# A change to a kernel

A Trainium2 kernel in Tile. Each change is traced through the code before it is run; then its result is given, and at the end why.

## The inputs

From the reference program:

~~~python
D_MODEL = 1024
BATCH = 1
SEQ = 1024
DEPTH = 1
GRID_W = 64
CTX_LEN = 256
CONV_DIM = 512
CONV_WIDTH = 31
MLSTM_HEADS = 4
MLSTM_HEAD_DIM = 128
MLSTM_DIM = MLSTM_HEADS * MLSTM_HEAD_DIM
MIX_DIM = CONV_DIM + MLSTM_DIM
N_GATES = 2 * 2 * MLSTM_HEADS
Q_OFF = 2 * CONV_DIM
K_OFF = Q_OFF + MLSTM_DIM
V_OFF = K_OFF + MLSTM_DIM
O_OFF = V_OFF + MLSTM_DIM
G_OFF = O_OFF + MLSTM_DIM
IN_DIM = G_OFF + N_GATES
K_SCALE = MLSTM_HEAD_DIM ** -0.5
CHUNK = 64
D_FF = 2816
FFN_CONV_WIDTH = 3
N_MOD = 6
EPS = 1e-6
kernel_name = 'hybrid_conformer_mlstm_prefix_block'
_drawn_inputs = setup_inputs
def setup_inputs(seed: int = 0) -> dict:
    key = jax.random.key(seed)
    ks = jax.random.split(key, 20)
    def nrm(k, shape, std):
        return std * jax.random.normal(k, shape, jnp.float32)
    x = nrm(ks[0], (BATCH, SEQ, D_MODEL), 1.0)
    c = nrm(ks[1], (BATCH, D_MODEL), 1.0)
    ctx = nrm(ks[2], (BATCH, CTX_LEN, D_MODEL), 1.0)
    c_ctx = nrm(ks[3], (D_MODEL,), 1.0)
    w_ada = nrm(ks[4], (DEPTH, D_MODEL, N_MOD * D_MODEL), 0.5 * D_MODEL ** -0.5)
    b_ada = nrm(ks[5], (DEPTH, N_MOD * D_MODEL), 0.02)
    norm_g = 1.0 + nrm(ks[6], (DEPTH, 4, D_MODEL), 0.02)
    w_in = nrm(ks[7], (DEPTH, D_MODEL, IN_DIM), D_MODEL ** -0.5)
    f_bias = jnp.linspace(3.0, 6.0, MLSTM_HEADS, dtype=jnp.float32) + nrm(ks[8], (DEPTH, 2, 1, MLSTM_HEADS), 0.1)
    i_bias = nrm(ks[9], (DEPTH, 2, 1, MLSTM_HEADS), 0.1)
    b_gates = jnp.concatenate([i_bias, f_bias], axis=2).reshape(DEPTH, N_GATES)
    conv_w = nrm(ks[10], (DEPTH, CONV_WIDTH, CONV_DIM), CONV_WIDTH ** -0.5)
    conv_b = nrm(ks[11], (DEPTH, CONV_DIM), 0.02)
    conv_ln_g = 1.0 + nrm(ks[12], (DEPTH, CONV_DIM), 0.02)
    conv_ln_b = nrm(ks[13], (DEPTH, CONV_DIM), 0.02)
    mlstm_norm_g = 1.0 + nrm(ks[14], (DEPTH, MLSTM_DIM), 0.02)
    w_out = nrm(ks[15], (DEPTH, MIX_DIM, D_MODEL), MIX_DIM ** -0.5)
    w_up = nrm(ks[16], (DEPTH, D_MODEL, 2 * D_FF), D_MODEL ** -0.5)
    ffn_conv_w = nrm(ks[17], (DEPTH, FFN_CONV_WIDTH, D_FF), FFN_CONV_WIDTH ** -0.5)
    ffn_conv_b = nrm(ks[18], (DEPTH, D_FF), 0.02)
    w_down = nrm(ks[19], (DEPTH, D_FF, D_MODEL), D_FF ** -0.5)
    return {'x': x, 'c': c, 'ctx': ctx, 'c_ctx': c_ctx, 'w_ada': w_ada, 'b_ada': b_ada,
            'norm_g': norm_g, 'w_in': w_in, 'b_gates': b_gates, 'conv_w': conv_w,
            'conv_b': conv_b, 'conv_ln_g': conv_ln_g, 'conv_ln_b': conv_ln_b,
            'mlstm_norm_g': mlstm_norm_g, 'w_out': w_out, 'w_up': w_up,
            'ffn_conv_w': ffn_conv_w, 'ffn_conv_b': ffn_conv_b, 'w_down': w_down}
def setup_inputs(seed=0):
    import zlib
    import numpy as np
    out = dict(_drawn_inputs(seed))
    spreads = {}
    factors = {'norm_g': 3.256,
     'conv_b': 6.336,
     'conv_ln_g': 8.0,
     'conv_ln_b': 8.0,
     'mlstm_norm_g': 8.0,
     'ffn_conv_b': 8.0}
    for name, (base, spread) in spreads.items():
        noise = np.random.default_rng([zlib.crc32(name.encode()), seed]).standard_normal(out[name].shape)
        drawn = base * np.exp(spread * noise) if base else spread * noise
        out[name] = jnp.asarray(drawn.astype(out[name].dtype))
    for name, factor in factors.items():
        out[name] = (out[name] * factor).astype(out[name].dtype)
    return out
~~~

## The kernel

This version passes the check below.

~~~python
from contextlib import ExitStack, contextmanager
import concourse.bass as bass
import concourse.tile as tile
from concourse import mybir
from concourse.masks import make_identity
from concourse._compat import with_exitstack
F32 = mybir.dt.float32
F32R = mybir.dt.float32r
AF = mybir.ActivationFunctionType
ALU = mybir.AluOpType
P = 128
D = 1024
KT = D // P
NX = 1024
NC = 256
DFF = 2816
NFF = DFF // P
HD = 128
NH = 4
EPS = 1e-6
K_SCALE = HD ** -0.5
CW = 31
W = 64
NS = 308
@with_exitstack
def hybrid_block(ctx: ExitStack, tc: tile.TileContext, x, cx, cc, small, gb, w_ada,
                 wblk, wva, wvb, w_out, w_up, w_down, out):
    nc = tc.nc
    act, dve, pool, pe, sp = nc.scalar, nc.vector, nc.gpsimd, nc.tensor, nc.sync
    ctx.enter_context(tc.manual_schedule(engines={mybir.EngineType.SP}))
    const = ctx.enter_context(tc.tile_pool(name="const", bufs=1))
    s16 = ctx.enter_context(tc.tile_pool(name="s16", bufs=6))
    wp = ctx.enter_context(tc.tile_pool(name="wp", bufs=11))
    rawp = ctx.enter_context(tc.tile_pool(name="rawp", bufs=3))
    t4 = ctx.enter_context(tc.tile_pool(name="t4", bufs=10))
    sm = ctx.enter_context(tc.tile_pool(name="sm", bufs=2))
    mm = ctx.enter_context(tc.tile_pool(name="mm", bufs=4, space=bass.MemoryType.PSUM))
    tp = ctx.enter_context(tc.tile_pool(name="tp", bufs=4, space=bass.MemoryType.PSUM))
    dr = ctx.enter_context(tc.tile_pool(name="dr", bufs=1, space=bass.MemoryType.DRAM))
    def S16(dt=F32):
        return s16.tile([P, 4096], dt, tag="s16", name="s16")
    def WT(n=1024, dt=F32R):
        return wp.tile([P, n], dt, tag="w", name="w")
    def RAW(n=1024):
        return rawp.tile([P, n], F32, tag="raw", name="raw")
    def T4(dt=F32, n=1024):
        return t4.tile([P, n], dt, tag="t4", name="t4")
    def MM():
        return mm.tile([P, 512], F32, tag="mm", name="mm")
    def TP():
        return tp.tile([P, 512], F32, tag="tp", name="tp")
    def H2(n=512):
        return sm.tile([P, 512], F32, tag="h2", name="h2", bufs=8)[:, 0:n]
    def SM(n, tag, p=P, dt=F32, bufs=None):
        return sm.tile([p, n], dt, tag=tag, name=tag, bufs=bufs)
    @contextmanager
    def prio(off):
        save = tc.cur_priority
        tc.cur_priority = save + off
        yield
        tc.cur_priority = save
    ident = const.tile([P, P], F32, name="ident")
    make_identity(nc, ident)
    ones = const.tile([P, P], F32, name="ones")
    pool.memset(ones, 1.0)
    eps = const.tile([P, 1], F32, name="eps")
    pool.memset(eps, EPS)
    zero = const.tile([P, 1], F32, name="zero")
    pool.memset(zero, 0.0)
    mhalf = const.tile([P, 4], F32, name="mhalf")
    pool.memset(mhalf, -0.5)
    tri = []
    for d in range(2):
        m = const.tile([P, P], F32, name=f"tri{d}")
        pool.memset(m, 1.0)
        sgn = 1 if d == 0 else -1
        pool.affine_select(out=m, in_=m, pattern=[[sgn, P]], compare_op=ALU.is_ge, fill=0.0,
                           base=0, channel_multiplier=-sgn)
        tri.append(m)
    sml = const.tile([P, NS], F32, name="sml")
    sp.dma_start(sml, small)
    b_ada = sml[:, 0:48].rearrange("p (c k) -> p c k", k=KT)
    norm_g = sml[:, 48:80].rearrange("p (c k) -> p c k", k=KT)
    conv_b, ln_g, ln_b, hn_g = sml[:, 80:84], sml[:, 84:88], sml[:, 88:92], sml[:, 92:96]
    conv_w = sml[:, 96:220].rearrange("p (j t) -> p j t", t=CW)
    fw = sml[:, 220:286].rearrange("p (f t) -> p f t", t=3)
    fb = sml[:, 286:308]
    def split(raw, n=1024, eng=None):
        hi, lo = WT(n), WT(n)
        act.activation(out=hi, in_=raw, func=AF.Copy)
        (eng or pool).tensor_tensor(out=lo, in0=raw, in1=hi.bitcast(F32), op=ALU.subtract)
        return hi, lo
    def rsqrt_pow(out, v, n, tag, scale=1.0):
        w = SM(n, tag + "w")
        dve.tensor_scalar(out=w, in0=v, scalar1=scale, scalar2=EPS, op0=ALU.mult, op1=ALU.add)
        pool.tensor_tensor(out=out, in0=w, in1=mhalf[:, 0:n], op=ALU.pow)
    def run(g):
        for _ in g:
            pass
    def mm_block(o, w, hi, lo, ks=range(KT)):
        for k in ks:
            pe.matmul(o, w[0][:, k], hi[:, k], start=(k == 0), stop=False)
            pe.matmul(o, w[0][:, k], lo[:, k], start=False, stop=False)
            yield
        for k in ks:
            pe.matmul(o, w[1][:, k], hi[:, k], start=False, stop=(k == KT - 1))
            if k % 2:
                yield
    def load_raw(i):
        r = RAW()
        sp.dma_start(r, wblk[i])
        return r
    def split_blk(r, eng=None):
        hi, lo = split(r, eng=eng)
        return hi.rearrange("p (k n) -> p k n", k=8), lo.rearrange("p (k n) -> p k n", k=8)
    def load_blk(i):
        return split_blk(load_raw(i))
    xT = [S16().rearrange("p (k n) -> p k n", n=NX) for _ in range(2)]
    hT = []
    for hf in range(2):
        hi, lo = S16(F32R), S16(F32R)
        hT.append((hi.rearrange("p (k n) -> p k n", k=8), lo.rearrange("p (k n) -> p k n", k=8)))
    ss = SM(8, "ssx")
    rst = SM(8, "rstx")
    xt = {}
    AB = const.tile([P, 4, 8], F32, name="AB")
    mod = const.tile([P, 2, 6, 8], F32, name="mod")
    b1 = const.tile([P, 8], F32, name="b1")
    b4 = const.tile([P, 8], F32, name="b4")
    dve.tensor_scalar(out=b1, in0=b_ada[:, 1], scalar1=1.0, scalar2=None, op0=ALU.add)
    dve.tensor_scalar(out=b4, in0=b_ada[:, 4], scalar1=1.0, scalar2=None, op0=ALU.add)
    def x_load(hf):
        for t in range(4 * hf, 4 * hf + 4):
            xt[t] = T4()
            sp.dma_start(xt[t], x[t * P:(t + 1) * P, :])
    def x_norm(t):
        junk = hT[1][1][:, 2 * (t % 4):2 * (t % 4) + 2, :]
        act.activation(out=junk, in_=xt[t].rearrange("p (k n) -> p k n", k=2), func=AF.Square, accum_out=ss[:, t:t + 1])
        rsqrt_pow(rst[:, t:t + 1], ss[:, t:t + 1], 1, f"x{t % 2}", 1.0 / D)
        dve.tensor_scalar(out=xt[t], in0=xt[t], scalar1=rst[:, t:t + 1], scalar2=None, op0=ALU.mult)
    def x_transpose(hf):
        for k in range(KT):
            ps = TP()
            for t in range(4):
                pe.transpose(ps[:, t * P:(t + 1) * P], xt[4 * hf + t][:, k * P:(k + 1) * P], ident)
            dst = xT[k // 4][:, k % 4, hf * 512:(hf + 1) * 512]
            act.copy(out=dst, in_=ps)
    def silu_rows(dst, w, eng=None):
        sp.dma_start(dst[0:1, :], cc[w:w + 1, :])
        for hf in range(2):
            ps = TP()
            pe.matmul(ps, ones[0:1, :], dst[0:1, hf * 512:(hf + 1) * 512], start=True, stop=True)
            act.activation(out=dst[:, hf * 512:(hf + 1) * 512], in_=ps, func=AF.Silu)
    def mod_sum(r, s, w, ch, k):
        dve.scalar_tensor_tensor(out=r, in0=r, scalar=1.0, in1=s, op0=ALU.mult, op1=ALU.mult,
                                 accum_out=mod[:, w, ch, k:k + 1])
    def scale_shift(w, ch, A, B, g, ks=slice(0, KT)):
        one = b1 if ch == 0 else b4
        dve.tensor_tensor(out=A[:, ks], in0=mod[:, w, ch + 1, ks], in1=one[:, ks], op=ALU.add)
        dve.tensor_tensor(out=A[:, ks], in0=A[:, ks], in1=g[:, ks], op=ALU.mult)
        dve.tensor_tensor(out=B[:, ks], in0=mod[:, w, ch, ks], in1=b_ada[:, ch, ks], op=ALU.add)
    ada_raw = {}
    def mod_load(k):
        for ch in (1, 0):
            a = WT(1024, F32) if k < 3 else T4()
            sp.dma_start(a, w_ada[ch * KT + k])
            ada_raw[k, ch] = a
    def mod_k(k):
        for ch in (1, 0):
            mod_sum(ada_raw[k, ch], sx, 0, ch, k)
        scale_shift(0, 0, AB[:, 0], AB[:, 2], norm_g[:, 0], slice(k, k + 1))
    def mod_apply(k, hf):
        hi, lo = hT[hf]
        tmp = H2()
        src = xT[k // 4][:, k % 4, hf * 512:(hf + 1) * 512]
        if k >= 6 and hf:
            dve.tensor_scalar(out=tmp, in0=src, scalar1=AB[:, 0, k:k + 1], scalar2=AB[:, 2, k:k + 1], op0=ALU.mult,
                              op1=ALU.add)
            dve.tensor_copy(out=hi[:, k, :], in_=tmp)
        else:
            act.activation(out=tmp, in_=src, func=AF.Identity, scale=AB[:, 0, k:k + 1], bias=AB[:, 2, k:k + 1])
            act.activation(out=hi[:, k, :], in_=tmp, func=AF.Copy)
        (dve if k >= 6 and hf else pool).tensor_tensor(out=lo[:, k, :], in0=tmp, in1=hi[:, k, :].bitcast(F32),
                                                       op=ALU.subtract)
    u = {}
    def glu_evac(j, hf, pg, pa):
        sig = H2()
        act.activation(out=sig, in_=pg, func=AF.Sigmoid)
        dve.tensor_tensor(out=u[j][:, hf * 512:(hf + 1) * 512], in0=pa, in1=sig, op=ALU.mult)
    def conv(j):
        uv = u[j].rearrange("p (r c) -> p r c", c=W)
        act.activation(out=accf[:, j], in_=u[j], func=AF.Identity, scale=conv_w[:, j, 15:16],
                       bias=conv_b[:, j:j + 1])
        for t in range(CW):
            o = t - 15
            if o == 0:
                continue
            lo, hi = max(0, -o), min(W, W - o)
            dst = acc[:, j, :, lo:hi]
            dve.scalar_tensor_tensor(out=dst, in0=uv[:, :, lo + o:hi + o], scalar=conv_w[:, j, t:t + 1],
                                     in1=dst, op0=ALU.mult, op1=ALU.add)
    AB2 = const.tile([P, 2, 8], F32, name="AB2")
    Gt = {}
    def ada_stream(jobs):
        for w, ch, done in jobs:
            s = ada_rows(w)
            for k in range(KT):
                r = RAW()
                sp.dma_start(r, w_ada[ch * KT + k])
                mod_sum(r, s, w, ch, k)
                yield
            if done:
                done()
    rows = {}
    def ada_rows(w):
        if w not in rows:
            rows[w] = T4()
            silu_rows(rows[w], w)
        return rows[w]
    def gate_row(ch, g):
        gc = SM(8, "gcl", bufs=1)
        dve.tensor_tensor(out=gc, in0=mod[:, 0, ch], in1=b_ada[:, ch], op=ALU.add)
        dve.tensor_tensor(out=gc, in0=gc, in1=norm_g[:, g], op=ALU.mult)
        dg = RAW()
        for k in range(KT):
            act.mul(out=dg[:, k * P:(k + 1) * P], in_=ident, mul=gc[:, k:k + 1])
        G = SM(1024, "G", bufs=1)
        for hf in range(2):
            cs = slice(hf * 512, (hf + 1) * 512)
            ps = TP()
            pe.matmul(ps, ones, dg[:, cs], start=True, stop=True)
            act.copy(out=G[:, cs], in_=ps)
        Gt[ch] = G
    ada_g = ada_stream(((1, 1, None), (1, 0, lambda: scale_shift(1, 0, AB[:, 1], AB[:, 3], norm_g[:, 0])),
                        (0, 4, None), (0, 3, lambda: scale_shift(0, 3, AB2[:, 0], AB2[:, 1], norm_g[:, 2])),
                        (0, 2, None)))
    def ada_step(n):
        for _ in range(n):
            next(ada_g, None)
    def ctx_prepare():
        nonlocal hcT
        ct = [T4() for _ in range(2)]
        for t in range(2):
            sp.dma_start(ct[t], cx[t * P:(t + 1) * P, :])
        ssc = SM(2, "ssc")
        rsc = SM(2, "rsc")
        for t in range(2):
            junk = RAW()
            act.activation(out=junk, in_=ct[t], func=AF.Square, accum_out=ssc[:, t:t + 1])
        rsqrt_pow(rsc, ssc, 2, "c", 1.0 / D)
        for t in range(2):
            dve.tensor_scalar(out=ct[t], in0=ct[t], scalar1=rsc[:, t:t + 1], scalar2=None, op0=ALU.mult)
        hcT = S16(F32R).rearrange("p (w k n) -> p w k n", w=2, k=8)
        for k2 in range(4):
            ps = TP()
            for kk in range(2):
                for t in range(2):
                    pe.transpose(ps[:, kk * 256 + t * P:kk * 256 + (t + 1) * P],
                                 ct[t][:, (2 * k2 + kk) * P:(2 * k2 + kk + 1) * P], ident)
            tmp = H2()
            for kk in range(2):
                k = 2 * k2 + kk
                dve.tensor_scalar(out=tmp[:, kk * 256:(kk + 1) * 256], in0=ps[:, kk * 256:(kk + 1) * 256],
                                  scalar1=AB[:, 1, k:k + 1], scalar2=AB[:, 3, k:k + 1], op0=ALU.mult, op1=ALU.add)
            hi, lo = hcT[:, 0, 2 * k2:2 * k2 + 2, :], hcT[:, 1, 2 * k2:2 * k2 + 2, :]
            tv = tmp.rearrange("p (k n) -> p k n", k=2)
            act.activation(out=hi, in_=tv, func=AF.Copy)
            dve.tensor_tensor(out=lo, in0=tv, in1=hi.bitcast(F32), op=ALU.subtract)
    hcT = None
    acc = accf = None
    def load_pair(j):
        raws = load_raw(2 * j), load_raw(2 * j + 1)
        return split_blk(raws[0]), split_blk(raws[1])
    def v_split(pas):
        n = 256 + 16 * pas
        wv = wvb if pas else wva
        pieces = []
        for (k0, k1) in ((0, 3), (3, 6), (6, 8)) if pas else ((0, 4), (4, 8)):
            r = RAW()
            c = (k1 - k0) * n
            sp.dma_start(r[:, 0:c], wv[:, k0 * n:k1 * n])
            hi, lo = WT(), WT()
            act.activation(out=hi[:, 0:c], in_=r[:, 0:c], func=AF.Copy)
            pool.tensor_tensor(out=lo[:, 0:c], in0=r[:, 0:c], in1=hi[:, 0:c].bitcast(F32), op=ALU.subtract)
            for k in range(k0, k1):
                s = slice((k - k0) * n, (k - k0 + 1) * n)
                pieces.append((hi[:, s], lo[:, s]))
        return pieces
    def glu0(j, k):
        for hf in range(2):
            hi, lo = hT[hf]
            for q in range(2):
                run(mm_block(ps0[j, hf][q], wg[j][q], hi, lo, (k,)))
    ET = mybir.EngineType
    wg = {}
    ps0 = {}
    with tc.manual_schedule(engines={ET.SP, ET.Pool, ET.PE, ET.DVE, ET.Activation}):
        sx = SM(1024, "G", bufs=1)
        rows[0] = sx
        silu_rows(sx, 0)
        x_load(0)
        mod_load(0)
        raws = load_raw(0), load_raw(1)
        x_load(1)
        mod_load(1)
        mod_load(2)
        for t in range(4):
            x_norm(t)
        x_transpose(0)
        mod_k(0)
        wg[0] = split_blk(raws[0], dve), split_blk(raws[1], dve)
        mod_apply(0, 0)
        for t in range(4, 8):
            x_norm(t)
        x_transpose(1)
        raws = load_raw(2), load_raw(3)
        for k in range(3, KT):
            mod_load(k)
        mod_apply(0, 1)
        for hf in range(2):
            ps0[0, hf] = MM(), MM()
        glu0(0, 0)
        for hf in range(2):
            ps0[1, hf] = TP(), TP()
        late = {3: (0, 1), 4: (2, 3), 5: (4,), 6: (5, 6), 7: (7,)}
        for k in range(1, KT):
            mod_k(k)
            mod_apply(k, 0)
            mod_apply(k, 1)
            glu0(0, k)
            if k == 2:
                wg[1] = split_blk(raws[0]), split_blk(raws[1])
            for kk in late.get(k, ()):
                glu0(1, kk)
        nxt_w = load_pair(2)
    for j in range(2):
        u[j] = T4()
        for hf in range(2):
            glu_evac(j, hf, *ps0[j, hf])
    acc = S16().rearrange("p (j r c) -> p j r c", j=4, c=W)
    accf = acc.rearrange("p j r c -> p j (r c)")
    vw = None
    with prio(100000):
        conv(0)
        conv(1)
    for j in range(2, 4):
        (wgl, wa), nxt_w = nxt_w, None
        if j < 3:
            nxt_w = load_pair(j + 1)
        else:
            vw = v_split(1)
        ada_step(8)
        u[j] = T4()
        for hf in range(2):
            hi, lo = hT[hf]
            pg, pa = MM(), MM()
            for q, w in ((pg, wgl), (pa, wa)):
                run(mm_block(q, w, hi, lo))
            glu_evac(j, hf, pg, pa)
        with prio(100000):
            conv(j)
    vx = {}
    vc = T4(F32, 8 * 129).rearrange("p (c h n) -> p c h n", c=2, h=NH)
    pool.memset(vc[:, :, :, 128:129], 1.0)
    gIF = H2(320).rearrange("p (y n) -> p y n", y=2)
    pool.memset(gIF, 0.0)
    gt = H2()
    gx = gt[:, 0:256].rearrange("p (y n) -> p y n", y=2)
    sp.dma_start(gx, gb.partition_broadcast(P))
    def gcols(t):
        st = 72 if t < 2 else 62
        return gIF[:, :, t:t + 2 * st].rearrange("p y (d e) -> p y d e", d=2)[:, :, :, 0:31:10]
    def gcol(d, h, c):
        return h * 10 + 2 + c if d == 0 else 64 + h * 10 + (c if c >= 0 else 10 + c)
    def hslice(t):
        if t < 2:
            return hcT[:, 0, :, t * P:(t + 1) * P], hcT[:, 1, :, t * P:(t + 1) * P]
        t -= 2
        hi, lo = hT[t // 4]
        s = slice((t % 4) * P, (t % 4 + 1) * P)
        return hi[:, :, s], lo[:, :, s]
    def vpass(pas, pieces):
        n = 256 + 16 * pas
        for h in (2 * pas, 2 * pas + 1):
            if h in vx:
                continue
            vx[h] = WT(8 * 129, F32).rearrange("p (c n) -> p c n", n=129)
            pool.memset(vx[h][:, :, 128:129], 1.0)
        for i, t in enumerate((2, 3, 4, 5, 6, 7, 8, 9, 0, 1)):
            if pas and i == 5:
                ctx_prepare()
            hi, lo = hslice(t)
            ps = MM()
            for k in range(KT):
                yield
                w = pieces[k]
                o = ps[:, 0:n]
                pe.matmul(o, hi[:, k], w[0], start=(k == 0), stop=False)
                pe.matmul(o, hi[:, k], w[1], start=False, stop=False)
                pe.matmul(o, lo[:, k], w[0], start=False, stop=(k == KT - 1))
            for h2 in range(2):
                h = 2 * pas + h2
                dst = vc[:, t, h, 0:128] if t < 2 else vx[h][:, t - 2, 0:128]
                act.copy(out=dst, in_=ps[:, h2 * 128:(h2 + 1) * 128])
            if pas:
                gv = ps[:, 256:272].rearrange("p (d y h) -> p d y h", d=2, y=2)
                dve.tensor_copy(out=gcols(t), in_=gv.rearrange("p d y h -> p y d h"))
    Rd = dr.tile([2, 40, P], F32, name="Rd")
    G128 = lambda n: const.tile([P, P], F32, name=n)
    ccol, ecol, wcol, thr, dec = (G128(n) for n in ("ccol", "ecol", "wcol", "thr", "dec"))
    def gates():
        gt2 = H2()
        dve.tensor_tensor(out=gx, in0=gIF[:, :, 0:P], in1=gx, op=ALU.add)
        gi, xf = gx[:, 0], gx[:, 1]
        ax = gt[:, 256:384]
        act.activation(out=ax, in_=xf, func=AF.Abs)
        act.activation(out=ax, in_=ax, func=AF.Exp, scale=-1.0)
        u1 = gt[:, 384:512]
        dve.tensor_scalar(out=u1, in0=ax, scalar1=1.0, scalar2=None, op0=ALU.add)
        dve.scalar_tensor_tensor(out=ax, in0=u1, scalar=-1.0, in1=ax, op0=ALU.add, op1=ALU.subtract)
        act.activation(out=u1, in_=u1, func=AF.Ln)
        dve.scalar_tensor_tensor(out=xf, in0=xf, scalar=0.0, in1=ax, op0=ALU.min, op1=ALU.add)
        dve.tensor_tensor(out=xf, in0=xf, in1=u1, op=ALU.subtract)
        yield
        yield
        ps = TP()
        for d in range(2):
            pe.matmul(ps[:, d * 64:(d + 1) * 64], tri[d], xf[:, d * 64:(d + 1) * 64], start=True, stop=True)
        pe.matmul(ps[0:1, 128:256], ones[:, 0:1], xf, start=True, stop=True)
        for d in range(2):
            dve.tensor_scalar(out=tri[d], in0=tri[d], scalar1=2e30, scalar2=-1e30, op0=ALU.mult, op1=ALU.add)
        bS = ax
        dve.tensor_copy(out=bS, in_=ps[:, 0:P])
        row = H2()[0:1, :]
        bl, ml, mo, mi = (row[:, n * P:(n + 1) * P] for n in range(4))
        dve.tensor_copy(out=bl, in_=ps[0:1, P:2 * P])
        dve.tensor_tensor(out=ccol, in0=gi, in1=bS, op=ALU.subtract)
        yield
        ps = TP()
        pe.transpose(ps[:, 0:P], ccol, ident)
        cT = u1
        dve.tensor_copy(out=cT, in_=ps[:, 0:P])
        M = gt2[:, 0:P]
        pool.memset(M, 0.0)
        dve.tensor_tensor_scan(out=M[0:40], data0=cT[0:40], data1=cT[0:40], initial=-3e38, op0=ALU.max, op1=ALU.max)
        dve.tensor_tensor_scan(out=M[64:104][:, ::-1], data0=cT[64:104][:, ::-1], data1=cT[64:104][:, ::-1],
                               initial=-3e38, op0=ALU.max, op1=ALU.max)
        sc = SM(4, "gsc", bufs=1)
        def last(dst, src):
            dve.tensor_copy(out=dst[0:64], in_=src[0:64, 127:128])
            dve.tensor_copy(out=dst[64:128], in_=src[64:128, 0:1])
        last(sc[:, 0:1], M)
        yield
        pe.transpose(ps[0:1, P:2 * P], sc[:, 0:1], ident)
        dve.tensor_copy(out=ml, in_=ps[0:1, P:2 * P])
        dve.memset(row[:, 2 * P:4 * P], 0.0)
        for h in range(NH):
            a = slice(h * 10, h * 10 + 10)
            dve.tensor_tensor_scan(out=mo[:, a], data0=ml[:, a], data1=bl[:, a], initial=0.0, op0=ALU.max, op1=ALU.add)
            a = slice(64 + h * 10, 64 + h * 10 + 10)
            dve.tensor_tensor_scan(out=mo[:, a][:, ::-1], data0=ml[:, a][:, ::-1], data1=bl[:, a][:, ::-1],
                                   initial=0.0, op0=ALU.max, op1=ALU.add)
        hc = lambda r, o: r[:, o:o + 40].rearrange("p (h c) -> p h c", h=NH)
        dve.tensor_copy(out=hc(mi, 0)[:, :, 1:10], in_=hc(mo, 0)[:, :, 0:9])
        dve.tensor_copy(out=hc(mi, 64)[:, :, 0:9], in_=hc(mo, 64)[:, :, 1:10])
        yield
        ps = TP()
        pe.matmul(ps[:, 0:1], mi, ones[0:1, 0:1], start=True, stop=True)
        mic = sc[:, 1:2]
        dve.tensor_copy(out=mic, in_=ps[:, 0:1])
        R, Wr = M, gt2[:, P:2 * P]
        dve.tensor_scalar(out=R, in0=M, scalar1=mic, scalar2=-1.0, op0=ALU.max, op1=ALU.mult)
        last(sc[:, 2:3], R)
        act.activation(out=Wr, in_=R, func=AF.Exp, bias=mic)
        eT = cT
        act.activation(out=eT, in_=cT, func=AF.Exp, bias=sc[:, 2:3])
        for d in range(2):
            sp.dma_start(Rd[d], R[64 * d:64 * d + 40])
        last(sc[:, 3:4], Wr)
        db = gi
        dve.tensor_copy(out=db, in_=sc[:, 3:4].to_broadcast((P, P)))
        pe.transpose(ps[:, 0:P], Wr, ident)
        pe.transpose(ps[:, P:2 * P], eT, ident)
        pe.transpose(ps[:, 2 * P:3 * P], R, ident)
        pe.matmul(ps[:, 3 * P:4 * P], db, ident, start=True, stop=True)
        dve.tensor_copy(out=wcol, in_=ps[:, 0:P])
        dve.tensor_copy(out=ecol, in_=ps[:, P:2 * P])
        dve.tensor_tensor(out=thr, in0=ps[:, 2 * P:3 * P], in1=bS, op=ALU.subtract)
        act.activation(out=thr, in_=thr, func=AF.Exp)
        dve.tensor_copy(out=dec, in_=ps[:, 3 * P:4 * P])
    def weave(a, b, ra, rb):
        live = [True, True]
        while live[0] or live[1]:
            for i, (g, r) in enumerate(((a, ra), (b, rb))):
                for _ in range(r):
                    if live[i] and next(g, StopIteration) is StopIteration:
                        live[i] = False
    ada_step(3)
    for _ in vpass(1, vw):
        pass
    vw = v_split(0)
    ada_step(3)
    for h in range(2):
        vx[h] = WT(8 * 129, F32).rearrange("p (c n) -> p c n", n=129)
        pool.memset(vx[h][:, :, 128:129], 1.0)
    order = [8, 12, 9, 10, 11, 13, 14, 15, 16, 17, 18, 19]
    ahead = {8: load_blk(8)}
    weave(vpass(0, vw), gates(), 12, 1)
    def proj(i, evac):
        w = ahead.pop(i)
        n = order.index(i) + 1
        if n < len(order):
            ahead[order[n]] = load_blk(order[n])
        ada_step(3)
        for hf in range(2):
            hi, lo = hT[hf]
            ps = MM()
            yield from mm_block(ps, w, hi, lo)
            evac(hf, ps)
        return w
    kT = [T4() for _ in range(NH)]
    C0 = WT(8 * 129, F32).rearrange("p (h d n) -> p h d n", h=NH, d=2)
    kTc = {}
    def project_k(h):
        def ek(hf, ps):
            act.activation(out=kT[h][:, hf * 512:(hf + 1) * 512], in_=ps, func=AF.Copy, scale=K_SCALE)
        w = yield from proj(8 + h, ek)
        ps = MM()
        yield from mm_block(ps[:, 0:256], w, hcT[:, 0], hcT[:, 1])
        kTc[h] = H2(256)
        act.activation(out=kTc[h], in_=ps[:, 0:256], func=AF.Copy, scale=K_SCALE)
    def upd(kw, v, cprev, decay, dst):
        ps = TP()
        pe.matmul(ps[:, 0:129], kw, v, start=True, stop=True)
        if cprev is None:
            dve.tensor_copy(out=dst, in_=ps[:, 0:129])
        else:
            dve.scalar_tensor_tensor(out=dst, in0=cprev, scalar=decay, in1=ps[:, 0:129], op0=ALU.mult, op1=ALU.add)
    def kscaled(src, n, t0, d, h):
        kw = H2(n * P)
        dve.tensor_tensor(out=kw.rearrange("p (t e) -> p t e", t=n), in0=src.rearrange("p (t e) -> p t e", t=n),
                          in1=ecol[:, gcol(d, h, t0):gcol(d, h, t0) + n].unsqueeze(2).to_broadcast((P, n, P)),
                          op=ALU.mult)
        return kw
    def ctx_state(h):
        ps = TP()
        for t in range(2):
            pe.transpose(ps[:, t * P:(t + 1) * P], kTc[h][:, t * P:(t + 1) * P], ident)
            yield
        for d, (a, b) in ((0, (0, 1)), (1, (1, 0))):
            kw = kscaled(ps[:, 0:256], 2, -2, d, h)
            yield
            upd(kw[:, a * P:(a + 1) * P], vc[:, a, h, :], None, None, C0[:, h, d])
            yield
            upd(kw[:, b * P:(b + 1) * P], vc[:, b, h, :], C0[:, h, d], dec[:, gcol(d, h, b - 2):gcol(d, h, b - 2) + 1], C0[:, h, d])
    def project_q(h):
        qT = T4()
        def eq(hf, ps):
            act.copy(out=qT[:, hf * 512:(hf + 1) * 512], in_=ps)
        yield from proj(12 + h, eq)
        qs[h] = qT
    def mlstm_head(h):
        qT = qs[h]
        Dt = []
        for d in range(2):
            r = T4()
            r0 = h * 10 + 2 * (1 - d)
            sp.dma_start(r.rearrange("p (c n) -> p c n", n=P), Rd[d, r0:r0 + 8, :].partition_broadcast(P))
            for c in range(8):
                s = slice(c * P, (c + 1) * P)
                dve.scalar_tensor_tensor(out=r[:, s], in0=r[:, s], scalar=ccol[:, gcol(d, h, c):gcol(d, h, c) + 1],
                                         in1=tri[d], op0=ALU.add, op1=ALU.min)
            act.activation(out=r, in_=r, func=AF.Exp)
            Dt.append(r)
        kw = {}
        for g in range(2):
            ps = TP()
            for t in range(4):
                pe.transpose(ps[:, t * P:(t + 1) * P], kT[h][:, (4 * g + t) * P:(4 * g + t + 1) * P], ident)
                yield
            for d in range(2):
                kw[d, g] = kscaled(ps, 4, 4 * g, d, h)
        Cs = [WT(8 * 129, F32).rearrange("p (c d n) -> p c d n", c=4, d=2) for _ in range(2)]
        def centry(d, c):
            return Cs[c // 4][:, c % 4, d]
        act.copy(out=centry(0, 0), in_=C0[:, h, 0])
        act.copy(out=centry(1, 7), in_=C0[:, h, 1])
        for i in range(7):
            for d in range(2):
                c = i if d == 0 else 7 - i
                nx = c + 1 if d == 0 else c - 1
                upd(kw[d, c // 4][:, (c % 4) * P:(c % 4 + 1) * P], vx[h][:, c, :], centry(d, c),
                    dec[:, gcol(d, h, c):gcol(d, h, c) + 1], centry(d, nx))
                yield
        st = SM(48, "st").rearrange("p (c s) -> p c s", s=6)
        mv = SM(16, "mv").rearrange("p (c s) -> p c s", s=2)
        for g in range(2):
            hh = H2().rearrange("p (c n) -> p c n", n=P)
            s_ps = TP()
            for t in range(4):
                s = slice((4 * g + t) * P, (4 * g + t + 1) * P)
                pe.matmul(s_ps[:, t * P:(t + 1) * P], kT[h][:, s], qT[:, s], start=True, stop=True)
                yield
            for d in range(2):
                p = Dt[d][:, g * 512:(g + 1) * 512]
                dve.tensor_tensor(out=p, in0=s_ps, in1=p, op=ALU.mult)
            for t in range(4):
                if t == 2 and pend and hn is not None:
                    yield from tails()
                c = 4 * g + t
                cs = slice(c * P, (c + 1) * P)
                pv, pc = TP(), TP()
                nv = pv[:, 0:258].rearrange("p (d n) -> p d n", d=2)
                nc_ = pc[:, 0:258].rearrange("p (d n) -> p d n", d=2)
                pe.matmul(pc[:, 0:258], qT[:, cs], Cs[c // 4][:, c % 4].rearrange("p d n -> p (d n)"),
                          start=True, stop=True)
                yield
                for d in range(2):
                    pe.matmul(nv[:, d], Dt[d][:, cs], vx[h][:, c, :], start=True, stop=True)
                    yield
                gc = gcol(0, h, c)
                gs = slice(gc, gc + 63, 62)
                dn = SM(4, "dn")
                rr, rw = dn[:, 0:2], dn[:, 2:4]
                one = lambda v: v[:, :, 128:129].rearrange("p d o -> p (d o)")
                dve.tensor_tensor(out=rr, in0=one(nc_), in1=wcol[:, gs], op=ALU.mult)
                dve.tensor_tensor(out=rr, in0=one(nv), in1=rr, op=ALU.add)
                dve.scalar_tensor_tensor(out=rw, in0=rr, scalar=-1.0, in1=rr, op0=ALU.mult, op1=ALU.max)
                dve.tensor_tensor(out=rr, in0=rw, in1=thr[:, gs], op=ALU.max)
                dve.reciprocal(out=rr, in_=rr)
                dve.tensor_tensor(out=rw, in0=rr, in1=wcol[:, gs], op=ALU.mult)
                act.mul(out=hh[:, t], in_=nv[:, 0, 0:128], mul=rr[:, 0:1])
                for src, w in ((nv[:, 1], rr[:, 1:2]), (nc_[:, 0], rw[:, 0:1]), (nc_[:, 1], rw[:, 1:2])):
                    dve.scalar_tensor_tensor(out=hh[:, t], in0=src[:, 0:128], scalar=w, in1=hh[:, t],
                                             op0=ALU.mult, op1=ALU.add)
                dve.bn_stats(out=st[:, c], in_=hh[:, t])
                dve.bn_aggr(out=mv[:, c], in_=st[:, c])
            pend.append((h, g, hh, mv))
    def head_tail(h, g, hh, mv):
        rs = SM(4, "hrs")
        rsqrt_pow(rs, mv[:, 4 * g:4 * g + 4, 1], 4, "h")
        ps = TP()
        for t in range(4):
            dve.tensor_scalar(out=hh[:, t], in0=hh[:, t], scalar1=mv[:, 4 * g + t, 0:1], scalar2=rs[:, t:t + 1],
                              op0=ALU.subtract, op1=ALU.mult)
        for t in range(4):
            yield
            pe.transpose(ps[:, t * P:(t + 1) * P], hh[:, t], ident)
        dst = hn[:, h, g * 512:(g + 1) * 512]
        if (h, g) in sigs:
            dve.scalar_tensor_tensor(out=dst, in0=ps, scalar=hn_g[:, h:h + 1], in1=sigs[h, g], op0=ALU.mult,
                                     op1=ALU.mult)
        else:
            act.mul(out=dst, in_=ps, mul=hn_g[:, h:h + 1])
            hn_done.add((h, g))
    def tails():
        while pend:
            yield from head_tail(*pend.pop(0))
    hn = None
    pend, sigs, hn_done = [], {}, set()
    def project_o(j):
        def eo(hf, ps):
            sg = H2()
            act.activation(out=sg, in_=ps, func=AF.Sigmoid)
            if (j, hf) in hn_done:
                d = hn[:, j, hf * 512:(hf + 1) * 512]
                dve.tensor_tensor(out=d, in0=d, in1=sg, op=ALU.mult)
            else:
                sigs[j, hf] = sg
        yield from proj(16 + j, eo)
    uf = accf
    def conv_norm():
        for hf in range(2):
            xh = [T4().rearrange("p (t n) -> p t n", n=512) for _ in range(2)]
            mv = SM(8, "cmv").rearrange("p (t s) -> p t s", s=2)
            st = SM(24, "cst").rearrange("p (t s) -> p t s", s=6)
            for t in range(4):
                ps = TP()
                tok = slice((4 * hf + t) * P, (4 * hf + t + 1) * P)
                for j in range(4):
                    pe.transpose(ps[:, j * P:(j + 1) * P], uf[:, j, tok], ident)
                    yield
                dve.bn_stats(out=st[:, t], in_=ps)
                dve.bn_aggr(out=mv[:, t], in_=st[:, t])
                dve.tensor_scalar(out=xh[t // 2][:, t % 2], in0=ps, scalar1=mv[:, t, 0:1], scalar2=None,
                                  op0=ALU.subtract)
            rs = SM(4, "crs")
            rsqrt_pow(rs, mv[:, :, 1], 4, "h")
            for t in range(4):
                dve.tensor_scalar(out=xh[t // 2][:, t % 2], in0=xh[t // 2][:, t % 2], scalar1=rs[:, t:t + 1],
                                  scalar2=None, op0=ALU.mult)
            for j in range(4):
                ps = TP()
                for t in range(4):
                    pe.transpose(ps[:, t * P:(t + 1) * P], xh[t // 2][:, t % 2, j * P:(j + 1) * P], ident)
                    yield
                act.activation(out=uf[:, j, hf * 512:(hf + 1) * 512], in_=ps, func=AF.Silu,
                               scale=ln_g[:, j:j + 1], bias=ln_b[:, j:j + 1])
        conv_done.append(True)
    qs = {}
    conv_done = []
    def seq(*gens):
        for g in gens:
            yield from g
    def ctx_states(*hs):
        for h in hs:
            while h not in kTc:
                yield
            for _ in range(8):
                yield
            yield from ctx_state(h)
    def heads(*hs):
        for h in hs:
            while h not in qs:
                yield
            yield from mlstm_head(h)
            if h == 2:
                yield from conv_norm()
    mix = []
    wo = {0: [], 1: []}
    wo_ps = {}
    x1d = dr.tile([NX, D], F32, name="x1d")
    ssy = const.tile([P, 8, 2], F32, name="ssy")
    def mix_split(ks):
        for hf in range(2):
            if len(mix) < 2:
                mix.append(tuple(S16(F32R).rearrange("p (k n) -> p k n", k=8) for _ in range(2)))
            hi, lo = mix[hf]
            s = slice(hf * 512, (hf + 1) * 512)
            for k in ks:
                src = uf[:, k, s] if k < 4 else hn[:, k - 4, s]
                act.activation(out=hi[:, k], in_=src, func=AF.Copy)
                dve.tensor_tensor(out=lo[:, k], in0=src, in1=hi[:, k].bitcast(F32), op=ALU.subtract)
    def wo_load(c, kk):
        r = RAW()
        sp.dma_start(r.rearrange("p (k n) -> p k n", k=2),
                     w_out[2 * kk * P:(2 * kk + 2) * P, c * 512:(c + 1) * 512].rearrange("(k p) n -> p k n", p=P))
        hi, lo = split(r, eng=dve)
        for k in range(2):
            wo[c].append((hi[:, k * 512:(k + 1) * 512], lo[:, k * 512:(k + 1) * 512]))
    def wo_mm(ps, t, c, k):
        hi, lo = mix[t // 4]
        s = slice((t % 4) * P, (t % 4 + 1) * P)
        w = wo[c][k]
        pe.matmul(ps, hi[:, k, s], w[0], start=(k == 0), stop=False)
        pe.matmul(ps, hi[:, k, s], w[1], start=False, stop=False)
        pe.matmul(ps, lo[:, k, s], w[0], start=False, stop=(k == KT - 1))
    def wo_conv():
        while not conv_done:
            yield
        wo_load(0, 0)
        mix_split(range(4))
        wo_load(0, 1)
        for t in range(4):
            wo_ps[t] = MM()
        for k in range(4):
            for t in range(4):
                wo_mm(wo_ps[t], t, 0, k)
                yield
    run(project_k(0))
    weave(project_q(0), ctx_states(0), 3, 2)
    weave(seq(project_k(1), project_k(2), project_k(3)), seq(heads(0), ctx_states(1, 2, 3)), 3, 2)
    hn = S16().rearrange("p (h n) -> p h n", h=NH)
    weave(seq(*(project_q(h) for h in range(1, NH)), *(project_o(j) for j in range(NH)), wo_conv()),
          seq(heads(1, 2, 3), tails()), 3, 5)
    ada_step(100)
    gate_row(2, 1)
    for kk in (2, 3):
        wo_load(0, kk)
    mix_split(range(4, 8))
    y0 = [T4().rearrange("p (t n) -> p t n", n=512) for _ in range(4)]
    for t in range(8):
        if t < 4:
            ps = wo_ps[t]
        else:
            ps = MM()
        for k in range(4 if t < 4 else 0, KT):
            wo_mm(ps, t, 0, k)
        dve.tensor_tensor(out=y0[t // 2][:, t % 2], in0=ps, in1=Gt[2][:, 0:512], op=ALU.mult)
        junk = H2()
        act.activation(out=junk, in_=ps, func=AF.Square, accum_out=ssy[:, t, 0:1])
    for kk in range(4):
        wo_load(1, kk)
    h2T = {}
    xh = {}
    def out_tile(t):
        xr = T4()
        sp.dma_start(xr, x[t * P:(t + 1) * P, :])
        ps = MM()
        for k in range(KT):
            wo_mm(ps, t, 1, k)
            yield
        yg = H2()
        act.activation(out=yg, in_=ps, func=AF.Square, accum_out=ssy[:, t, 1:2])
        s1 = SM(1, "s1")
        dve.tensor_tensor(out=s1, in0=ssy[:, t, 0:1], in1=ssy[:, t, 1:2], op=ALU.add)
        r1 = SM(1, "r1")
        rsqrt_pow(r1, s1, 1, "y", 1.0 / D)
        dve.tensor_tensor(out=yg, in0=ps, in1=Gt[2][:, 512:1024], op=ALU.mult)
        x1 = T4()
        dve.scalar_tensor_tensor(out=x1[:, 0:512], in0=y0[t // 2][:, t % 2], scalar=r1, in1=xr[:, 0:512],
                                 op0=ALU.mult, op1=ALU.add)
        dve.scalar_tensor_tensor(out=x1[:, 512:1024], in0=yg, scalar=r1, in1=xr[:, 512:1024],
                                 op0=ALU.mult, op1=ALU.add)
        sp.dma_start(x1d[t * P:(t + 1) * P, :], x1)
        s2 = SM(1, "s2")
        act.activation(out=xr, in_=x1, func=AF.Square, accum_out=s2)
        r2 = SM(1, "r2")
        rsqrt_pow(r2, s2, 1, "z", 1.0 / D)
        dve.tensor_scalar(out=xr, in0=x1, scalar1=r2, scalar2=None, op0=ALU.mult)
        xh[t] = xr
    def h2_half(hf):
        hi = S16(F32R).rearrange("p (k n) -> p k n", k=8)
        lo = S16(F32R).rearrange("p (k n) -> p k n", k=8)
        h2T[hf] = (hi, lo)
        for k in range(KT):
            ps = TP()
            for t in range(4):
                pe.transpose(ps[:, t * P:(t + 1) * P], xh[4 * hf + t][:, k * P:(k + 1) * P], ident)
            yield
            tmp = H2()
            act.activation(out=tmp, in_=ps, func=AF.Identity, scale=AB2[:, 0, k:k + 1], bias=AB2[:, 1, k:k + 1])
            dve.tensor_copy(out=hi[:, k], in_=tmp)
            dve.tensor_tensor(out=lo[:, k], in0=tmp, in1=hi[:, k].bitcast(F32), op=ALU.subtract)
    cuts = [0, 2, 4, 7, 10, 13, 16, 19, 22]
    groups = [list(range(a, b)) for a, b in zip(cuts, cuts[1:])]
    zt = {}
    wt = {}
    def up_raw(f):
        raws = [RAW() for _ in range(2)]
        for q in range(2):
            sp.dma_start(raws[q], w_up[2 * f + q])
        return raws
    def up_load(f, raws=None, engs=(None, None)):
        ws = []
        for q, r in enumerate(raws or up_raw(f)):
            hi, lo = split(r, eng=engs[q])
            ws.append((hi.rearrange("p (k n) -> p k n", k=8), lo.rearrange("p (k n) -> p k n", k=8)))
        wt[f] = ws
    def up_half(f, hf):
        if f not in zt:
            zt[f] = (T4(F32R), T4(F32R))
        hi, lo = h2T[hf]
        pg, pv = MM(), MM()
        for q, ps in ((0, pg), (1, pv)):
            w = wt[f][q]
            yield from mm_block(ps, w, hi, lo)
        g = H2()
        act.activation(out=g, in_=pg, func=AF.Identity, scale=fw[:, f, 1:2], bias=fb[:, f:f + 1])
        g3, p3 = g.rearrange("p (r c) -> p r c", c=W), pg.rearrange("p (r c) -> p r c", c=W)
        dve.scalar_tensor_tensor(out=g3[:, :, 1:W], in0=p3[:, :, 0:W - 1], scalar=fw[:, f, 0:1],
                                 in1=g3[:, :, 1:W], op0=ALU.mult, op1=ALU.add)
        dve.scalar_tensor_tensor(out=g3[:, :, 0:W - 1], in0=p3[:, :, 1:W], scalar=fw[:, f, 2:3],
                                 in1=g3[:, :, 0:W - 1], op0=ALU.mult, op1=ALU.add)
        act.activation(out=g, in_=g, func=AF.Silu)
        dve.tensor_tensor(out=g, in0=pv, in1=g, op=ALU.mult)
        s = slice(hf * 512, (hf + 1) * 512)
        zh, zl = zt[f]
        act.activation(out=zh[:, s], in_=g, func=AF.Copy)
        dve.tensor_tensor(out=zl[:, s], in0=g, in1=zh[:, s].bitcast(F32), op=ALU.subtract)
    def load_down(grp, c):
        wd = []
        for i in range(0, len(grp), 2):
            nn = min(2, len(grp) - i)
            r = RAW()
            f0 = grp[i]
            sp.dma_start(r[:, 0:nn * 512].rearrange("p (k n) -> p k n", k=nn),
                         w_down[f0 * P:(f0 + nn) * P, c * 512:(c + 1) * 512].rearrange("(k p) n -> p k n", p=P))
            hi, lo = WT(), WT()
            act.activation(out=hi[:, 0:nn * 512], in_=r[:, 0:nn * 512], func=AF.Copy)
            pool.tensor_tensor(out=lo[:, 0:nn * 512], in0=r[:, 0:nn * 512], in1=hi[:, 0:nn * 512].bitcast(F32),
                               op=ALU.subtract)
            for k in range(nn):
                wd.append((hi[:, k * 512:(k + 1) * 512], lo[:, k * 512:(k + 1) * 512]))
        return wd
    def down_mm(grp, wd, t):
        ps = TP()
        s = slice(t * P, (t + 1) * P)
        for i, f in enumerate(grp):
            zh, zl = zt[f]
            pe.matmul(ps, zh[:, s], wd[i][0], start=(i == 0), stop=False)
            pe.matmul(ps, zh[:, s], wd[i][1], start=False, stop=False)
            pe.matmul(ps, zl[:, s], wd[i][0], start=False, stop=(i == len(grp) - 1))
        return ps
    def down(gi):
        grp = groups[gi]
        if gi < len(groups) - 1:
            for c in range(2):
                wd = load_down(grp, c)
                for t in range(8):
                    ps = down_mm(grp, wd, t)
                    y = yacc[t // 4][:, t % 4, c * 512:(c + 1) * 512]
                    if gi == 0:
                        dve.tensor_copy(out=y, in_=ps)
                    else:
                        dve.tensor_tensor(out=y, in0=ps, in1=y, op=ALU.add)
            return
        wds = [load_down(grp, c) for c in range(2)]
        x1s = [S16().rearrange("p (t n) -> p t n", t=4) for _ in range(2)]
        for b in range(2):
            sp.dma_start(x1s[b], x1d[b * 512:(b + 1) * 512, :].rearrange("(t p) n -> p t n", p=P))
        for t in range(8):
            ya = yacc[t // 4][:, t % 4]
            s2 = SM(2, "s2f")
            for c in range(2):
                ps = down_mm(grp, wds[c], t)
                y = ya[:, c * 512:(c + 1) * 512]
                dve.tensor_tensor(out=y, in0=ps, in1=y, op=ALU.add)
                junk = H2()
                act.activation(out=junk, in_=y, func=AF.Square, accum_out=s2[:, c:c + 1])
                dve.tensor_tensor(out=y, in0=y, in1=Gt[5][:, c * 512:(c + 1) * 512], op=ALU.mult)
            s1 = SM(1, "s1")
            dve.tensor_tensor(out=s1, in0=s2[:, 0:1], in1=s2[:, 1:2], op=ALU.add)
            r = SM(1, "r1")
            rsqrt_pow(r, s1, 1, "y", 1.0 / D)
            for c in range(2):
                cs = slice(c * 512, (c + 1) * 512)
                dve.scalar_tensor_tensor(out=ya[:, cs], in0=ya[:, cs], scalar=r, in1=x1s[t // 4][:, t % 4, cs],
                                         op0=ALU.mult, op1=ALU.add)
                sp.dma_start(out[0, t * P:(t + 1) * P, cs], ya[:, cs])
    for t in range(6):
        if t == 2:
            raws = up_raw(0)
        run(out_tile(t))
    up_load(0, raws, (None, dve))
    weave(seq(out_tile(6), out_tile(7)), h2_half(0), 2, 1)
    up_load(1)
    run(up_half(0, 0))
    weave(up_half(1, 0), h2_half(1), 3, 1)
    yacc = [S16().rearrange("p (t n) -> p t n", t=4) for _ in range(2)]
    run(up_half(0, 1))
    run(up_half(1, 1))
    nxt = 2
    del rows[0]
    ada_g = ada_stream(((0, 5, lambda: gate_row(5, 3)),))
    for gi, grp in enumerate(groups):
        upto = min(grp[-1] + 2, NFF)
        while nxt < upto:
            up_load(nxt)
            ada_step(3)
            for hf in range(2):
                run(up_half(nxt, hf))
            nxt += 1
        down(gi)
_OUTS = [((1, 1024, 1024), 'float32')]
def layout(inputs):
    import numpy as np
    g = {k: np.asarray(v) for k, v in inputs.items()}
    c8 = lambda v: np.asarray(v).reshape(-1, P).T
    blk = lambda w: np.ascontiguousarray(w.reshape(KT, P, -1).transpose(1, 0, 2)).reshape(P, -1)
    x = g['x'].reshape(NX, D)
    cx = g['ctx'].reshape(NC, D)
    w_in = g['w_in'][0]
    sm = np.zeros((P, NS), x.dtype)
    sm[:, 0:48] = c8(g['b_ada'][0])
    sm[:, 48:80] = c8(g['norm_g'][0])
    sm[:, 80:84] = c8(g['conv_b'][0])
    sm[:, 84:88] = c8(g['conv_ln_g'][0])
    sm[:, 88:92] = c8(g['conv_ln_b'][0])
    sm[:, 92:96] = c8(g['mlstm_norm_g'][0])
    sm[:, 96:220] = g['conv_w'][0].reshape(CW, 4, P).transpose(2, 1, 0).reshape(P, -1)
    sm[:, 220:286] = g['ffn_conv_w'][0].reshape(3, NFF, P).transpose(2, 1, 0).reshape(P, -1)
    sm[:, 286:308] = c8(g['ffn_conv_b'][0])
    cc = np.stack([g['c'][0], g['c_ctx']])
    bg = g['b_gates'][0].reshape(2, 2, NH)
    w_ada = np.ascontiguousarray(g['w_ada'][0].T).reshape(48, P, D)
    gb = np.zeros((2, P), x.dtype)
    gb[1] = 30.0
    for d in range(2):
        for y in range(2):
            gb[y, 64 * d:64 * d + 40] = np.repeat(bg[d, y], 10)
    offs = []
    for j in range(4):
        offs += [512 + j * P, j * P]
    for h in range(4):
        offs += [1536 + h * P]
    for h in range(4):
        offs += [1024 + h * P]
    for j in range(4):
        offs += [2560 + j * P]
    wblk = np.stack([blk(w_in[:, o:o + P]) for o in offs])
    wva = blk(w_in[:, 2048:2304])
    wvb = blk(np.concatenate([w_in[:, 2304:2560], w_in[:, 3072:3088]], axis=1))
    wu = g['w_up'][0]
    w_up = np.stack([blk(wu[:, q * DFF + f * P:q * DFF + (f + 1) * P]) for f in range(NFF) for q in (1, 0)])
    return {'x': x, 'cx': cx, 'cc': cc, 'small': sm, 'gb': gb, 'w_ada': w_ada,
            'wblk': wblk, 'wva': wva, 'wvb': wvb, 'w_out': g['w_out'][0], 'w_up': w_up, 'w_down': g['w_down'][0]}
def kernel(**inputs):
    import numpy as _np
    import concourse.bacc as _bacc
    import concourse.tile as _tile
    from concourse import mybir as _mybir
    from concourse.bass_utils import run_bass_kernel_spmd as _run
    nc = _bacc.Bacc("TRN2", target_bir_lowering=False, num_devices=1, dynamic_dma_scratch_size=2048)
    arrays, args = {}, []
    for name, a in layout(inputs).items():
        a = _np.ascontiguousarray(a)
        arrays[f"in_{name}_dram"] = a
        args.append(nc.dram_tensor(f"in_{name}_dram", a.shape, _mybir.dt.from_np(a.dtype), kind="ExternalInput").ap())
    for i, (shape, dtype) in enumerate(_OUTS):
        dt = _mybir.dt.from_np(_np.dtype(dtype))
        args.append(nc.dram_tensor(f"out_{i}_dram", shape, dt, kind="ExternalOutput").ap())
    with _tile.TileContext(nc) as tc:
        hybrid_block(tc, *args)
    r = _run(nc, [arrays], core_ids=[0])
    got = tuple(r.results[0][f"out_{i}_dram"] for i in range(len(_OUTS)))
    return got[0]
~~~

## The check

Each version is built for the chip and then run in the instruction-level simulator with its race detector on. The run must end, and the outputs must be finite and agree with the reference within bounds. A version can fail by a data race, a semaphore race, a deadlock, NaN or inf, wrong values, a read of memory that it has not written, or a refusal by the build. The simulator fills memory that was never written with NaN and refuses most reads of bytes that still belong to an earlier tile. Tile gives a tile its slot at its first write; tiles of one tag take their slots in the order in which the code first writes them, while other ready work may be reordered; a deadlock over slots is found when the kernel is built.

## Change 1, to the kernel above

~~~diff
--- before.py
+++ after.py
@@ -138,13 +138,19 @@
         act.activation(out=junk, in_=xt[t].rearrange("p (k n) -> p k n", k=2), func=AF.Square, accum_out=ss[:, t:t + 1])
         rsqrt_pow(rst[:, t:t + 1], ss[:, t:t + 1], 1, f"x{t % 2}", 1.0 / D)
         dve.tensor_scalar(out=xt[t], in0=xt[t], scalar1=rst[:, t:t + 1], scalar2=None, op0=ALU.mult)
-    def x_transpose(hf):
-        for k in range(KT):
-            ps = TP()
-            for t in range(4):
-                pe.transpose(ps[:, t * P:(t + 1) * P], xt[4 * hf + t][:, k * P:(k + 1) * P], ident)
-            dst = xT[k // 4][:, k % 4, hf * 512:(hf + 1) * 512]
-            act.copy(out=dst, in_=ps)
+    def x_pair(pr, PS):
+        for q in range(4):
+            ps = PS()
+            for kk in range(2):
+                for t in range(2):
+                    pe.transpose(ps[:, kk * 256 + t * P:kk * 256 + (t + 1) * P],
+                                 xt[2 * pr + t][:, (2 * q + kk) * P:(2 * q + kk + 1) * P], ident)
+            dst = xT[q // 2][:, 2 * q % 4:2 * q % 4 + 2, pr * 256:(pr + 1) * 256]
+            src = ps.rearrange("p (k n) -> p k n", k=2)
+            if q % 2:
+                dve.tensor_copy(out=dst, in_=src)
+            else:
+                act.copy(out=dst, in_=src)
     def silu_rows(dst, w, eng=None):
         sp.dma_start(dst[0:1, :], cc[w:w + 1, :])
         for hf in range(2):
@@ -286,8 +292,8 @@
                 s = slice((k - k0) * n, (k - k0 + 1) * n)
                 pieces.append((hi[:, s], lo[:, s]))
         return pieces
-    def glu0(j, k):
-        for hf in range(2):
+    def glu0(j, k, hfs=(0, 1)):
+        for hf in hfs:
             hi, lo = hT[hf]
             for q in range(2):
                 run(mm_block(ps0[j, hf][q], wg[j][q], hi, lo, (k,)))
@@ -302,36 +308,40 @@
         mod_load(0)
         raws = load_raw(0), load_raw(1)
         x_load(1)
-        mod_load(1)
-        mod_load(2)
-        for t in range(4):
-            x_norm(t)
-        x_transpose(0)
+        x_norm(0)
+        x_norm(1)
+        x_pair(0, TP)
+        x_norm(2)
+        x_norm(3)
+        x_pair(1, MM)
         mod_k(0)
         wg[0] = split_blk(raws[0], dve), split_blk(raws[1], dve)
         mod_apply(0, 0)
-        for t in range(4, 8):
-            x_norm(t)
-        x_transpose(1)
         raws = load_raw(2), load_raw(3)
-        for k in range(3, KT):
+        x_norm(4)
+        x_norm(5)
+        x_pair(2, TP)
+        for hf in range(2):
+            ps0[0, hf] = MM(), MM()
+        glu0(0, 0, (0,))
+        x_norm(6)
+        x_norm(7)
+        x_pair(3, TP)
+        for k in range(1, KT):
             mod_load(k)
         mod_apply(0, 1)
-        for hf in range(2):
-            ps0[0, hf] = MM(), MM()
-        glu0(0, 0)
+        glu0(0, 0, (1,))
+        wg[1] = split_blk(raws[0], dve), split_blk(raws[1], dve)
         for hf in range(2):
             ps0[1, hf] = TP(), TP()
-        late = {3: (0, 1), 4: (2, 3), 5: (4,), 6: (5, 6), 7: (7,)}
         for k in range(1, KT):
             mod_k(k)
             mod_apply(k, 0)
             mod_apply(k, 1)
             glu0(0, k)
-            if k == 2:
-                wg[1] = split_blk(raws[0]), split_blk(raws[1])
-            for kk in late.get(k, ()):
-                glu0(1, kk)
+            if k == 1:
+                glu0(1, 0)
+            glu0(1, k)
         nxt_w = load_pair(2)
     for j in range(2):
         u[j] = T4()
~~~

### Trace

1. The hunks, in order.
 - `x_transpose` becomes `x_pair(pr, PS)`: PSUM tiles of the `tp` or `mm` tag, four 128-wide transposes per tile, evacuated into `xT[q // 2]` by ScalarE or VectorE.
 - `glu0` gains `hfs`, which selects halves of `ps0[j, hf]`.
 - The prologue changes. `mod_load(1)` and `mod_load(2)` move after the last `x_pair`, into `for k in range(1, KT)`. `x_norm` and `x_pair` interleave. `load_raw(2), load_raw(3)` moves up.
 - `wg[1]` is now split before the `k` loop, with `dve` as the subtract engine. It used to be split inside the loop at `k == 2`.
 - The `late` table goes, and `glu0(1, k)` runs on every trip. Tags touched are `w` (11 slots), `t4` (10), `raw` (3), `mm` (4) and `tp` (4).

2. `x_pair` indices. For q=0, `xT[0][:, 0:2, ...]`. For q=1, `2 * q % 4` is 2, so `xT[0][:, 2:4]`. For q=3, `xT[1][:, 2:4]`. The columns are `pr * 256` to `(pr + 1) * 256`, so pr=0 gives 0:256 and pr=3 gives 768:1024. The source column `kk * 256 + t * P` viewed as `(k n)` with k=2 gives [128, 2, 256], which matches the destination. The input slice `(2 * q + kk) * P` is the k-tile 2q+kk, and that is where the destination places it. The layout equals the old one.

3. Are the new operands legal? VectorE and ScalarE read one PSUM tensor in fp32 and write SBUF. A transpose writes fp32 to PSUM from fp32 input, one bank per tile (512 fp32 = 2 KiB). Nothing accumulates across the four transposes, so clearing of written bits does not matter. Both operations are allowed.

4. Does `mod_apply(0, 0)` read columns not yet written? It reads `xT[0][:, 0, 0:512]`, which needs pairs 0 and 1, and both precede it. `mod_apply(0, 1)` reads 512:1024, from pairs 2 and 3, which also precede it. `x_norm` writes its junk into `hT[1][1]` slices for t%4. The last such write (t=7) precedes `mod_apply(0, 1)`, the first real write there, and Tile orders the overlapping writes. No stale value reaches `glu0`.

5. PSUM slots. `tp`: two tiles in `silu_rows`, four for pair 0, four for pair 2, four for pair 3, then four for `ps0[1, hf]`. Each earlier group is evacuated by copies that stand before the next group needs its slots. `mm`: pair 1 takes four, copied out before `ps0[0, hf]` takes four. The copies precede in both engine queues, so no circular wait arises. In `glu0(0, 0, (0,))` and then `(1,)`, each accumulator gets its `start` at k=0 exactly once. The new loop gives `glu0(1, 0)` at k=1, then k=1..7, with stop at 7.

6. `raw` slots. `load_raw(0)` and `load_raw(1)` take two and `load_raw(2)` takes the third. `load_raw(3)` needs raw 0, released by the first `wg[0]` split, whose ScalarE and VectorE instructions stand earlier in code and need only loads SP has already issued. SP waits there but makes progress.

7. `t4` slots. `xt[0]` to `xt[7]` take eight. `mod_load(3)` takes the last two. `mod_load(4)` to `mod_load(7)` need eight more, which are the `xt` tiles, last read by the `x_pair` transposes. All of those precede and need nothing from these loads. That is exactly 8 released for 8 wanted.

8. `w` slots, in code order of first write. `mod_load(0)`: `WT(1024, F32) if k < 3`, two tiles (1, 2). `wg[0]`: `hi, lo = WT(n), WT(n)` twice, four tiles (3-6). `mod_load(1)` and `mod_load(2)`: four tiles (7-10). Then `wg[1] = split_blk(raws[0], dve), split_blk(raws[1], dve)`: hi, lo, hi, lo, tiles 11-14. There are 11 slots.

9. Which of the first ten are released before tile 14 is written? Tiles 1 and 2 are last read by `mod_k(0)`, which stands earlier: two released. Tiles 3-6 (`wg[0]`) are read by `glu0(0, k)` up to k=7, inside the later loop. Tiles 7 and 8 are read by `mod_k(1)` and tiles 9 and 10 by `mod_k(2)`, both in the later loop. So 11 + 2 = 13 tiles can be placed: 11 in the free slot, 12 and 13 in those of tiles 1 and 2. Tile 14 is the `lo` of the second block.

10. Can tile 14 get a slot later? Its first write is `(eng or pool).tensor_tensor(out=lo, ...)` with `eng=dve`, so it sits in VectorE's order. The next release would come from `mod_k(1)`, whose `mod_sum` is `dve.scalar_tensor_tensor`, also VectorE and after that subtract. `with tc.manual_schedule(engines={ET.SP, ET.Pool, ET.PE, ET.DVE, ET.Activation})` covers this section, so VectorE keeps code order. The subtract waits for a slot that only a later VectorE instruction frees. The `wg[0]` slots do not help: `glu0(0, 1)` and onward need `mod_apply(k, ...)`, which needs `AB` from `mod_k(k)`, behind the same subtract.

11. Does the old code confirm the count? There the split came after `mod_k(2)`, so all six ada tiles in `w` were released: 10 - 6 + 4 = 8 live, well inside 11. Moving the split ahead of `mod_k(1)` and `mod_k(2)` is what makes live tiles 8 + 4 = 12 against 11.

12. Could the four `mod_load` tiles take slots after `wg[1]` instead? Tiles of one tag are first written in code order, and `for k in range(1, KT): mod_load(k)` precedes the split. Taking them later would not be the code's order.

13. Weighing. The transposes, PSUM tiles, `raw` and `t4` slots and operand rules close. The `w` pool does not: twelve live tiles against eleven slots, with the release behind the waiter on the same VectorE order. This is independent of timing and is met while the slots are assigned. The forecast is a deadlock found at build time.

Verdict before the run: it deadlocks (chance of passing: 4 in 100).

### Result

The version deadlocked.

~~~text
DeadlockException: Deadlock detected!
Tile w_363 (needed by I-365, InstTensorTensor from kernel.py::91) is waiting for a slot of tag 'w' (without tag= or offset=, a tile's tag is its name) of pool 'wp' (bufs=11); all of that tag's slots are held by w_226, w_227, w_230, w_231, w_320, w_322, w_324, w_326, w_358, w_359, w_362.
Tile raw_731 (needed by I-732, InstDMACopy from kernel.py::111) is waiting for a slot of tag 'raw' (without tag= or offset=, a tile's tag is its name) of pool 'rawp' (bufs=3); all of that tag's slots are held by raw_240, raw_641, raw_643.
If the tiles on a line above must be live at the same time, raise bufs= for their tag or give some of them another tag.
  line 1013, in kernel: with _tile.TileContext(nc) as tc:
~~~

## Trying a fix

Steps 8 to 10 found this fault. The message's `w_363` is tile 14, needed by `I-365`, the `lo` subtract. The eleven holders are the four `wg[0]` tiles, the four tiles of `mod_load(1)` and `mod_load(2)`, and the first three tiles of `wg[1]`. The `raw_731` line is a consequence.

~~~diff
--- before.py
+++ after.py
@@ -332,5 +332,4 @@
         mod_apply(0, 1)
         glu0(0, 0, (1,))
-        wg[1] = split_blk(raws[0], dve), split_blk(raws[1], dve)
         for hf in range(2):
             ps0[1, hf] = TP(), TP()
@@ -341,4 +340,5 @@
             glu0(0, k)
             if k == 1:
+                wg[1] = split_blk(raws[0], dve), split_blk(raws[1], dve)
                 glu0(1, 0)
             glu0(1, k)
~~~

Behind `mod_k(1)` the subtract finds two more `w` slots free: four `wg[0]` tiles, two of `mod_load(2)` and four of `wg[1]` make ten against eleven. The split still precedes `glu0(1, 0)`. `load_pair(2)` then needs one slot beyond three free ones, released after `glu0(0, 7)`, which stands earlier. Its `raw` tiles wait only for the moved split. The remaining risk is a fault in the new transpose order that the failed build hid; the trace closes those counts. Chance of passing: 88 in 100.

The patched version passed the check.

The pass confirms that the split fits behind `mod_k(1)`; it was not run on a chip. The patch cures the fault for the check. It gives up placing the `wg[1]` split ahead of the loop; by the same count, directly behind `mod_k(1)` would be another place, which was not run. "Its `raw` tiles wait only for the moved split" is false: the first of `load_pair(2)` takes the slot of `load_raw(1)`, which the `wg[0]` split frees.

## Why change 1 failed

The rule, from the check's text: tiles of one tag take slots at their first write, in code order. When no slot is free, a first write on a hand-ordered engine never gets one if every instruction that could free one stands later on that engine or depends on something that does. Before the change the split stood at `k == 2`, after `mod_k(2)`, so 4 + 4 = 8 `w` tiles were live.

On a chip. The build stops while the instructions are being ordered, so no program exists and nothing reaches a chip.

The trace in hindsight. Steps 8 to 10 decided it, and the message bears them out. Step 11's 10 - 6 + 4 = 8 also holds.

The message settles the doubt in step 12, because the four `mod_load` tiles are among the holders. Step 7's count of 8 + 2 + 8 = 18 `t4` tiles over ten slots holds for the failing version and, unaltered, for the patched version, which passed. The trace named no second fault, and the run showed none.

To carry over. When a split or load moves ahead of a loop whose trips release slots of the same tag, count the tiles live at its last first-write against `bufs`, and check whether the releasing instruction stands later on the same hand-ordered engine or depends on one that does.
